# A change to a kernel

A Trainium2 kernel in Tile. Each change is traced through the code before it is run; then its result is given, and at the end why.

## The inputs

From the reference program:

~~~python
D_MODEL = 1024
BATCH = 1
SEQ = 2048
DEPTH = 1
RET_HEADS = 4
RET_DK = 64
RET_DV = 128
RET_CHUNK = 128
RET_ROPE_BASE = 10000.0
SWA_HEADS = 8
SWA_KV_HEADS = 2
SWA_HEAD_DIM = 64
SWA_GROUP = SWA_HEADS // SWA_KV_HEADS
WINDOW = 128
SWA_BLOCK = WINDOW
NUM_BUCKETS = 32
MAX_DISTANCE = 128
RET_QK = RET_HEADS * RET_DK
RET_V = RET_HEADS * RET_DV
SWA_Q = SWA_HEADS * SWA_HEAD_DIM
SWA_KV = SWA_KV_HEADS * SWA_HEAD_DIM
D_MIX = RET_V + SWA_Q
SPLIT_SIZES = (RET_QK, RET_QK, RET_V, RET_V, SWA_Q, SWA_KV, SWA_KV, SWA_Q)
D_IN = sum(SPLIT_SIZES)
NORM_EPS = 1e-6
GN_EPS = 1e-5
NEG_INF = -1e30
kernel_name = "hybrid_retention_swa_sink_layer"
_drawn_inputs = setup_inputs
def setup_inputs(seed: int = 0) -> dict:
    key = jax.random.key(seed)
    ks = jax.random.split(key, 9)
    f32 = jnp.float32
    x = jax.random.normal(ks[0], (BATCH, SEQ, D_MODEL), f32)
    norm_w = 1.0 + 0.02 * jax.random.normal(ks[1], (D_MODEL,), f32)
    w_in = jax.random.normal(ks[2], (D_MODEL, D_IN), f32) * D_MODEL ** -0.5
    ret_norm_w = 1.0 + 0.02 * jax.random.normal(ks[3], (RET_V,), f32)
    q_norm_w = 1.0 + 0.02 * jax.random.normal(ks[4], (SWA_HEAD_DIM,), f32)
    k_norm_w = 1.0 + 0.02 * jax.random.normal(ks[5], (SWA_HEAD_DIM,), f32)
    sinks = 0.5 * jax.random.normal(ks[6], (SWA_HEADS,), f32)
    rel_bias = 0.1 * jax.random.normal(ks[7], (NUM_BUCKETS, SWA_HEADS), f32)
    w_out = jax.random.normal(ks[8], (D_MIX, D_MODEL), f32) * D_MIX ** -0.5
    return {"x": x, "norm_w": norm_w, "w_in": w_in, "ret_norm_w": ret_norm_w,
            "q_norm_w": q_norm_w, "k_norm_w": k_norm_w, "sinks": sinks,
            "rel_bias": rel_bias, "w_out": w_out}
def setup_inputs(seed=0):
    import zlib
    import numpy as np
    out = dict(_drawn_inputs(seed))
    spreads = {}
    factors = {'norm_w': 3.249,
     'ret_norm_w': 7.665,
     'q_norm_w': 8.0,
     'k_norm_w': 8.0,
     'sinks': 8.0,
     'rel_bias': 8.0}
    for name, (base, spread) in spreads.items():
        noise = np.random.default_rng([zlib.crc32(name.encode()), seed]).standard_normal(out[name].shape)
        drawn = base * np.exp(spread * noise) if base else spread * noise
        out[name] = __import__('jax').numpy.asarray(drawn.astype(out[name].dtype))
    for name, factor in factors.items():
        out[name] = (out[name] * factor).astype(out[name].dtype)
    return out
~~~

## The kernel

This version passes the check below. Parts that the changes do not touch are left out, as marked.

~~~python
import bisect
import itertools
import numpy as np
import concourse.bass as bass
import concourse.tile as tile
from concourse import mybir
from concourse._compat import with_exitstack
from concourse.masks import make_identity
F32 = mybir.dt.float32
F32R = mybir.dt.float32r
I32 = mybir.dt.int32
AF = mybir.ActivationFunctionType
ALU = mybir.AluOpType
PSUM = bass.MemoryType.PSUM
DRAM = bass.MemoryType.DRAM
S, D = 2048, 1024
P = 128
NCH = S // P
NP = NCH // 2
KT = D // P
RH, RDK, RDV = 4, 64, 128
AH, KVH, HD = 8, 2, 64
GRP = AH // KVH
NEG = -1e30
NORM_EPS = 1e-6
GN_EPS = 1e-5
RSQRT_MAGIC = 1597463007.0
# ... lines 28 to 35 stand in the diff
class Turns:
    def __init__(self, many):
        groups = [range(p, min(p + many, NP)) for p in range(0, NP, many)]
        self.all = [(m, p) for step in STEPS for group in groups for m in step for p in group]
        self.at = {mp: i for i, mp in enumerate(self.all)}
        self.first = {m: min(self.at[m, p] for p in range(NP)) for m in range(1, 8)}
FOURS, THREES, TWOS = Turns(4), Turns(3), Turns(2)
OPENING = 4
# ... lines 44 to 50 stand in the diff
    def __init__(self, tag=None, shape=None, dtype=F32, name="", share=None, ap=None):
        self.tag, self.shape, self.dtype, self.name, self.share = tag, shape, dtype, name, share
        self.ap, self.left, self.end = ap, 0, 0.0
        self.writer, self.readers = None, []
    def __call__(self):
        return self.ap
class Part(Buf):
    def __init__(self, whole, of):
        super().__init__()
        self.whole, self.of = whole, of
    def __call__(self):
        return self.of(self.whole())
class Op:
    __slots__ = ("cost", "go", "bufs", "new", "due", "after", "left", "ready", "n", "end", "seen", "set", "label", "by")
class Program:
    def __init__(self, alloc, engines):
        self.ops, self.alloc, self.engines = [], alloc, engines
    def op(self, cost, go, r=(), w=(), due=0.0, table=None, label="", also=()):
        o = Op()
        o.cost, o.go, o.due, o.after, o.set, o.label = cost, go, due, [], table, label
        o.n, o.left, o.ready, o.end, o.seen, o.by = len(self.ops), 0, 0.0, 0.0, 0.0, None
        deps = set()
        for b in r:
            if b.writer is not None:
                deps.add(b.writer)
        for b in w:
            if b.writer is not None:
                deps.add(b.writer)
            deps.update(b.readers)
        for b in r:
            b.readers.append(o)
        for b in w:
            b.writer, b.readers = o, []
        o.bufs = list(dict.fromkeys((*r, *w, *also)))
        for b in o.bufs:
            b.left += 1
        o.new = [b for b in (*w, *also) if b.ap is None and b.tag]
        for d in deps:
            if d is not o:
                d.after.append(o)
                o.left += 1
        self.ops.append(o)
        return o
    def emit(self):
# ... lines 95 to 109 left out
        while done < count:
            best = None
            for e, found in avail.items():
                top = None
                base = free[e]
# ... lines 115 to 162 left out
            (s, _, _, o, wait), e = best
# ... lines 164 to 225 left out
def dve(n, two=False, lat=0.08):
    return (0.067 + n / 960, 0.067 + n / 960 + lat, two)
def act(n, more=0.0):
    return (0.094 + n / 1200 + more, 0.2 + n / 1200 + more, False)
def pool(n, two=True):
    return (0.05 + n * (2.34e-3 if two else 1.08e-3), 0.13 + n * (2.34e-3 if two else 1.08e-3), True)
def both(n):
    return {"V": dve(n, True)}
def small(n=1):
# ... lines 235 to 238 left out
def f32(n, count):
    t = count * (n / 600 + 0.01)
    return {"T": (t, t + 0.25, False)}
def turns(count):
    t = 0.109 * count
    return {"T": (t, t + 0.25, False)}
def dma(kb, issue=0.45):
    return {"Q": (kb / 310, 2.6, issue)}
# ... lines 247 to 261 left out
        self.order, self.engine = order, engine
# ... lines 263 to 266 left out
def layer(ctx, tc, xt, xfirst, xtok, nw, w_in, w_rn, qkw, sinks, biasg, rope, dmask, gpow, w_out, out):
    nc = tc.nc
    order = Order(tc)
    V, G, A, Q, T = (Engine(order, e) for e in (nc.vector, nc.gpsimd, nc.scalar, nc.sync, nc.tensor))
    const = ctx.enter_context(tc.tile_pool(name="const", bufs=1))
    sbuf = ctx.enter_context(tc.tile_pool(name="pool", bufs=1))
    little = ctx.enter_context(tc.tile_pool(name="small", bufs=SMALL))
    psum = ctx.enter_context(tc.tile_pool(name="psum", bufs=1, space=PSUM))
    dram = ctx.enter_context(tc.tile_pool(name="dram", bufs=1, space=DRAM))
# ... lines 276 to 284 left out
    def kb(name, share, dtype=F32):
        return Buf("k", None, dtype, name, share)
    def hb(name):
        return Buf("h", None, F32, name)
    def sb(name, shape):
        return Buf(name, shape, F32, name)
    def ps(share="rest", name="m"):
        return Buf("bank", None, F32, name, share)
# ... lines 293 to 297 left out
    def given(ap):
        return Buf(ap=ap)
    BESIDE = {"A": (0.4, 3.5, False)}
    def load(b, src, due, kbytes=256, to=lambda t: t, cost=None, also=(), of=lambda t: t):
        op(
            cost or dma(kbytes), lambda e: e.dma_start(to(b()), of(src())), [src], [b], due, label=f"load {b.name}",
            also=also,
        )
    def store(dst, b, due, kbytes=256, of=lambda t: t):
# ... lines 307 to 309 left out
    ident = fixed([P, P], "ident")
    nw_sb = fixed([P, KT], "nw_sb")
    wr = fixed([P, 4], "wr")
# ... lines 313 to 326 left out
    akv_rows = dram.tile([(NCH + 1) * P, 512], F32, name="aq1_dram")
    akv_dram = {c: Buf(name="aq1_dram", ap=akv_rows[(c + 1) * P : (c + 2) * P, :]) for c in range(-1, NCH)}
# ... lines 329 to 333 left out
    def rsqrt(eng, y, x, n, due, yb, xb, tag, cost=None):
# ... lines 335 to 343 left out
        for _ in range(3):
# ... lines 345 to 359 left out
    def split(raw, n, due, share, name, scale=None):
# ... lines 361 to 386 left out
    def combine(a, b, alu, n, due, place=None, share=None, name="", scale=None):
# ... lines 388 to 403 left out
    def weights(src, c0, n, scale, base, seq):
        W = {m: [None] * 4 for m in range(1, 8)}
        at = {m: base + seq.first[m] for m in W}
        col, cols = scale
        def raw(q, i, due):
# ... lines 409 to 414 left out
        def by(k):
            return (col, k) if k < cols else None
        def part(m, i, t, scale=None):
            W[m][i] = split(t, n, at[m] - 1.5 + 0.1 * i, "wh", "w", scale)
# ... lines 419 to 450 left out
    def blocks(src, base, seq, keep):
        B, held = {}, {}
# ... lines 453 to 472 left out
    def kept_blocks(base, seq):
        B = {}
        of = {
            1: lambda p: x_in(2 * p, 0), 2: lambda p: x_in(2 * p, 1), 4: lambda p: x_in(2 * p + 1, 1),
            5: lambda p: s_dram[0][p], 6: lambda p: s_dram[1][p], 7: lambda p: s_dram[2][p], 3: lambda p: s_dram[3][p],
        }
# ... lines 479 to 490 left out
    def opening():
        made = []
        for k in range(KT // 2):
            t, hi, lo = kb("x", "raw"), kb("x", "x", F32R), kb("x", "x", F32R)
            load(t, given(xfirst[k]), -4.95 + 0.1 * k)
            parts = []
# ... lines 497 to 511 left out
    turn = Buf(name="turn", ap=())
    def products(B, W, n, base, seq, sink, plus=None, opening=None):
        s, u, t, bank = {}, {}, {}, {}
        def passes(m, acc, xh, xl, cols, k, d, goes_on, parts, which):
            wh, wl = W[m][k]
            def go(e):
                for i in which:
                    a, b = ((xh, wh), (xh, wl), (xl, wh))[i]
                    e.matmul(
                        acc()[:, :n], a()[:, cols], b()[:, :n], start=(not goes_on and k == i == 0),
                        stop=(k == 3 and i == 2), skip_group_check=goes_on,
                    )
            pairs = ((parts[0], wh), (parts[0], wl), (parts[1], wh))
            reads = list(dict.fromkeys(b for i in which for b in pairs[i]))
            op(f32r(n, len(which)), go, reads, [acc, turn], d, label=f"product {m}", also=(xh, xl, wh, wl))
        for m, p in seq.all:
# ... lines 528 to 533 left out
                bank[p] = ps("first" if opening else "block", "acc")
            acc = bank[p]
# ... lines 536 to 551 left out
            def add(dst, a, acc=acc, due=d - 3):
                op(
                    {"V": dve(n)}, lambda e: e.tensor_tensor(dst()[:, :n], acc()[:, :n], a()[:, :n], ALU.add),
# ... lines 555 to 558 left out
                op(both(n), lambda e: e.tensor_tensor(dst(), dst(), a(), ALU.add), [dst, a], [dst], due, label="more")
# ... lines 560 to 585 left out
    def last_product(x, w, d, t, p):
        (xh, xl), n = x, 256
        for i in range(2):
            acc, c = ps("block", "acc"), slice(i * n, (i + 1) * n)
            for k in range(4):
                wh, wl = w[k]
                def go(e, acc=acc, c=c, wh=wh, wl=wl, k=k):
                    for j, (a, b) in enumerate(((xh, wh), (xh, wl), (xl, wh))):
                        e.matmul(
                            acc()[:, :n], a()[:, k * P : (k + 1) * P], b()[:, c], start=(k == j == 0),
                            stop=(k == 3 and j == 2),
                        )
# ... lines 598 to 600 left out
                {"V": dve(n)}, lambda e, r=r, acc=acc: e.tensor_tensor(r(), acc()[:, :n], r(), ALU.add), [acc, t], [r],
# ... lines 602 to 608 left out
    def norms(base, step):
# ... lines 610 to 620 left out
        due = base + step * NCH
        ms = sb("ms", [P, NCH])
# ... lines 623 to 638 left out
    def retention(at):
        dm = kb("dm", "ret")
        load(dm, given(dmask.rearrange("p h i -> p (h i)")), at(0) - 4)
        state = None
        st = None
        for c in range(NCH):
# ... lines 645 to 652 left out
            load(v1, aq_dram[1][c], due - 3, 128, also=(v,), of=lambda t: t[:, 256:512])
            for j, r in enumerate((rstd_all, rsq_all)):
                def go(e, rp=rp, j=j, r=r, c=c):
                    t = rp().rearrange("p (s c) -> p s c", s=2)[:, :, j * P : (j + 1) * P]
                    e.activation(t, t, AF.Copy, scale=r()[:, c : c + 1])
                op({"A": act(256, 0.09)}, go, [rp, r], [rp], due - 2, label="scale rope")
            tcos, tsin, qk = kb("tcos", "ret"), kb("tsin", "ret"), kb("qk", "ret")
            for i, t in enumerate((tcos, tsin)):
                def go(e, t=t, i=i, a=a, rp=rp):
                    h = "p (h c) -> p h c"
                    e.tensor_tensor(
                        t().rearrange(h, h=2),
                        a().rearrange(h, h=2),
                        rp().rearrange("p (s c) -> p s c", s=2)[:, i : i + 1, :].to_broadcast([P, 2, 256]),
                        ALU.mult,
                    )
                op(both(512), go, [a0, a1, rp], [t], due, label="rotary", also=(a,))
            for i, alu in enumerate((ALU.subtract, ALU.add)):
                def go(e, i=i, alu=alu, tcos=tcos, tsin=tsin, qk=qk):
                    r = "p (h a f) -> p h a f"
                    x, y = (tcos, tsin) if i == 0 else (tsin, tcos)
                    e.tensor_tensor(
                        qk().rearrange("p (a b f) -> p a b f", b=2, f=32)[:, :, i, :],
                        x().rearrange(r, h=2, f=32)[:, 0],
                        y().rearrange(r, h=2, f=32)[:, 1],
                        alu,
                    )
                op(both(256), go, [tcos, tsin], [qk], due + 0.1, label="rotary sum")
            pt, qkT = ps(), kb("qkT", "ret")
            def go(e, pt=pt, qk=qk):
                for i in range(4):
                    e.transpose(pt()[:, i * P : (i + 1) * P], qk()[:, i * P : (i + 1) * P], ident())
            op(turns(4), go, [qk, ident], [pt], due + 0.2, "small", label="turn qk")
            op({"A": act(512)}, lambda e, pt=pt, qkT=qkT: e.activation(qkT(), pt(), AF.Copy), [pt], [qkT], due + 0.3,
               label="qkT")
            halves = (slice(0, 64), slice(64, 128))
# ... lines 689 to 712 stand in the diff
                    {"V": dve(256)},
                    lambda e, sT=sTs[i], pro=pros[i], i=i: e.tensor_tensor(
                        sT(), pro()[:, 256:512], dm()[:, i * 256 : (i + 1) * 256], ALU.mult
                    ),
                    [pros[i], dm], [sTs[i]], due + 0.5, label="decay",
                )
            def go(e, pros=pros, sTs=sTs, v=v, c=c):
                for pr in range(2):
                    for i in range(2):
                        h, s = 2 * pr + i, slice(pr * P, (pr + 1) * P)
                        e.matmul(
                            pros[i]()[:, s], sTs[i]()[:, s], v()[:, h * P : (h + 1) * P], start=(c == 0 and pr == 0),
                            stop=(pr == 1), skip_group_check=True,
                        )
            op(
                f32(P, 4), go, [*sTs, v0, v1], pros, due + 0.6, "small",
                label="outputs", also=(v,),
            )
            if c < NCH - 1:
                pkv, new = ps(), hb("state")
                def go(e, pkv=pkv, qk=qk, v=v):
                    for h in range(RH):
                        r = slice((h % 2) * 64, (h % 2) * 64 + 64)
                        e.matmul(
                            pkv()[r, (h // 2) * P : (h // 2 + 1) * P], qk()[:, 256 + h * 64 : 256 + (h + 1) * 64],
                            v()[:, h * P : (h + 1) * P], start=True, stop=True,
                        )
                op(f32(P, 2.5), go, [qk, v0, v1], [pkv], due - 1.0, "columns", label="update", also=(v,))
                if c == 0:
                    op(
                        {"V": dve(256)}, lambda e, new=new, pkv=pkv: e.tensor_copy(new(), pkv()[:, 0:256]),
                        [pkv], [new], due + 0.6, label="state",
                    )
                else:
                    def go(e, new=new, pkv=pkv, state=state):
                        for pr in range(2):
                            s = slice(pr * P, (pr + 1) * P)
                            e.scalar_tensor_tensor(
                                new()[:, s], state()[:, s], gp()[:, pr : pr + 1], pkv()[:, s],
                                op0=ALU.mult, op1=ALU.add,
                            )
                    op({"V": (0.52, 0.6, False)}, go, [pkv, state, gp], [new], due + 0.6, label="state")
                state = new
            ro = kb("ro", "ret")
            for i in range(2):
                def go(e, ro=ro, pro=pros[i], i=i):
                    by = "p (a b d) -> p a b d"
                    e.activation(
                        ro().rearrange(by, a=2, b=2)[:, :, i, :], pro()[:, 0:256].rearrange("p (a d) -> p a d", a=2), AF.Copy
                    )
# ... lines 763 to 766 left out
            def go(e, st=st, ro=ro, c=c):
                for h in range(RH):
                    e.bn_stats(st()[:, c % NORMED, h, :], ro()[:, h * P : (h + 1) * P])
# ... lines 770 to 772 left out
    def group_norm(st, ros, due):
        n = NORMED * RH
        msum, mdif, vsum, rg, nmu = (sb(t, [P, n]) for t in ("msum", "mdif", "vsum", "rg", "nmu"))
        sv = lambda i: st().rearrange("p c h s -> p (c h) s")[:, :, i]
        for go, r, w in (
            (lambda e: e.tensor_tensor(mdif(), sv(1), sv(4), ALU.subtract), [st], [mdif]),
            (lambda e: e.tensor_tensor(vsum(), sv(2), sv(5), ALU.add), [st], [vsum]),
            (lambda e: e.tensor_tensor(msum(), sv(1), sv(4), ALU.add), [st], [msum]),
            (lambda e: e.scalar_tensor_tensor(mdif(), mdif(), 0.25, mdif(), op0=ALU.mult, op1=ALU.mult), [mdif], [mdif]),
            (
                lambda e: e.tensor_scalar(vsum(), vsum(), 1.0 / RDV, GN_EPS, op0=ALU.mult, op1=ALU.add),
                [vsum], [vsum],
            ),
            (lambda e: e.tensor_tensor(vsum(), vsum(), mdif(), ALU.add), [vsum, mdif], [vsum]),
        ):
            op(small(), go, r, w, due, label="group norm")
        rsqrt("V", rg, vsum, n, due, rg, vsum, "rgn")
        op(
            small(), lambda e: e.scalar_tensor_tensor(nmu(), msum(), -0.5, rg(), op0=ALU.mult, op1=ALU.mult),
            [msum, rg], [nmu], due, label="group norm",
        )
        for c, ro in ros:
            def go(e, ro=ro, c=c):
                for h in range(RH):
                    hs, k = slice(h * P, (h + 1) * P), c % NORMED * RH + h
                    e.activation(ro()[:, hs], ro()[:, hs], AF.Identity, scale=rg()[:, k : k + 1], bias=nmu()[:, k : k + 1])
            op({"A": (1.55, 1.65, False)}, go, [ro, rg, nmu], [ro], due + 0.5, label="normalise")
            store(ro_dram[c], ro, due + 0.6)
    def window(at):
        nsnk = fixed([P, AH], "nsnk")
        op(small(), lambda e: e.tensor_scalar(nsnk(), snk(), -1.0, None, op0=ALU.mult), [snk], [nsnk], at(0) - 4)
        op(
            small(),
            lambda e: e.scalar_tensor_tensor(wqk(), wq()[:, 0, :], -(HD**-0.5), wq()[:, 1, :], op0=ALU.mult, op1=ALU.mult),
            [wq], [wqk], at(0) - 4,
        )
        bias_t = [[], []]
# ... lines 810 to 823 stand in the diff
            a, b = kb("aq", "att"), sb("akv", [P, P])
            load(a, aq_dram[0][c], at(c) - 4)
            load(b, aq_dram[1][c], at(c) - 4, 64, of=lambda t: t[:, :P])
# ... lines 827 to 880 stand in the diff
               label="so")
            store(so_dram[c + k], so, due + 2.2)
    def qk_sums(p, row, col, b, due):
        c = 2 * p + row
        m, o = ((512, 0), (128, 8))[col]
        sq, hs = kb("sq", "norm"), qk_batches[p >= FIRST_PAIRS][0]
        at = 2 * (p - FIRST_PAIRS * (p >= FIRST_PAIRS)) + row
        later = due + (22 if row + col == 0 else 3)
        op({"A": act(m)}, lambda e: e.activation(sq()[:, :m], b()[:, :m], AF.Square), [b], [sq], later, label="square qk")
        op(
            {"V": dve(m)},
            lambda e: e.tensor_reduce(
                hs()[:, at, o : o + m // HD], sq()[:, :m].rearrange("p (h d) -> p h d", d=HD), mybir.AxisListType.X, ALU.add
            ),
            [sq], [hs], later, label="sum qk",
        )
        if col == 1:
            op(
                {"A": act(128, 0.09)},
                lambda e: e.activation(b()[:, 128:256], b()[:, 128:256], AF.Copy, scale=rstd_all()[:, c : c + 1]),
                [b, rstd_all], [b], max(due + 1, 36), label="scale v",
            )
        store(aq_dram[col][c], b, due + 10)
    def qk_norms(i, due):
        hs, fac = qk_batches[i]
        c0, n = (0, 2 * FIRST_PAIRS) if i == 0 else (2 * FIRST_PAIRS, NCH - 2 * FIRST_PAIRS)
        flat = "p c h -> p (c h)"
        def by_token(t):
            return t()[:, c0 : c0 + n].unsqueeze(2).to_broadcast([P, n, 10])
        cost = {"G": (0.3 + n * 0.02, 0.36 + n * 0.02, True)}
        op(cost, lambda e: e.tensor_tensor(hs(), hs(), by_token(r2_all), ALU.mult), [hs, r2_all], [hs], due)
        op(
            cost, lambda e: e.tensor_scalar(hs(), hs(), 1.0, NORM_EPS, op0=ALU.mult, op1=ALU.add), [hs], [hs], due
        )
        fv, hv = (Part(t, lambda x: x.rearrange(flat)) for t in (fac, hs))
# ... lines 916 to 924 stand in the diff
            e.tensor_tensor(
                qn().rearrange(hd, d=HD), a().rearrange(hd, d=HD), fac()[:, 0:8].unsqueeze(2).to_broadcast([P, 8, HD]),
                ALU.mult,
            )
        op(both(512), go, [a, facs], [qn], due, label="qn")
        def go(e):
            for g in range(KVH):
                e.scalar_tensor_tensor(
                    kn()[:, g * HD : (g + 1) * HD], b()[:, g * HD : (g + 1) * HD], fac()[:, 8 + g : 9 + g],
                    wqk(), op0=ALU.mult, op1=ALU.mult,
                )
        op({"V": (0.4, 0.48, True)}, go, [b, facs, wqk], [kn], due, label="kn")
        pk, pq = ps(), ps()
        op(
            turns(1), lambda e: e.transpose(pk()[:, 0:P], kn(), ident()), [kn, ident], [pk], due + 0.2, "small",
            label="turn k",
        )
        def go(e):
            for i in range(4):
                e.transpose(pq()[:, i * P : (i + 1) * P], qn()[:, i * P : (i + 1) * P], ident())
        op(turns(4), go, [qn, ident], [pq], due + 0.2, "small", label="turn q")
        qT = kb("qT", "att")
        def go(e):
            b4 = ks_t().rearrange("p (b t) -> p b t", t=P)
            e.activation(
                b4[:, 1:3, :] if slot == 0 else b4[:, 0:4:3, :],
                pk()[:, 0:P].unsqueeze(1).to_broadcast([P, 2, P]), AF.Copy,
            )
        op({"A": act(256)}, go, [pk], [ks_t], due + 0.3, label="ks")
        op({"A": act(512)}, lambda e: e.activation(qT(), pq(), AF.Copy), [pq], [qT], due + 0.35, label="qT")
# ... lines 955 to 1005 stand in the diff
            pm, own = pms[g], owns[g]
            pp, pT = ps(), kb("pT", "att")
# ... lines 1008 to 1020 stand in the diff
        op(
            small(), lambda e: e.tensor_tensor(es(), nm(), nsnk(), ALU.subtract), [*nms, nsnk], [es], due + 1.2,
            label="sink", also=(nm,),
        )
        op({"A": act(8)}, lambda e: e.activation(es(), es(), AF.Exp), [es], [es], due + 1.6, "exp", label="exp sink")
        def go(e):
            e.tensor_tensor(es(), den(), es(), ALU.add)
            e.reciprocal(rden_all[c](), es())
        op(small(2), go, [es, *dens], [es, rden_all[c]], due + 1.8, label="denominator", also=(den,))
        return pTs, owns, own_parts
    mixes = {}
    def gate(n, c, due, g):
        o, pm = kb("go", "mix"), ps()
        load(o, (ro_dram, so_dram)[n][c], due - 4)
        op(
            {"A": act(512, 0.09)},
            lambda e: e.activation(g(), g(), AF.Silu, scale=rstd_all()[:, c : c + 1]),
            [g, rstd_all], [g], due - 1, "silu", label="silu",
        )
        if n == 0:
            op(
                both(512), lambda e: e.tensor_tensor(o(), o(), g(), ALU.mult), [g, o], [o], due,
                label="gate",
            )
        else:
            def go(e):
                gv = g().rearrange("p (m g d) -> p m g d", g=KVH, d=HD)
                rden = rden_all[c]().rearrange("p (m g) -> p m g", g=KVH).unsqueeze(3)
                e.tensor_tensor(gv, gv, rden.to_broadcast([P, GRP, KVH, HD]), ALU.mult)
            op(both(512), go, [g, rden_all[c]], [g], due, label="gate")
        t = o if n == 0 else g
        def go(e):
            for i in range(4):
                e.transpose(pm()[:, i * P : (i + 1) * P], t()[:, i * P : (i + 1) * P], ident())
        op(turns(4), go, [t, ident], [pm], due + 0.3, "small", label="turn gated")
# ... lines 1056 to 1059 left out
                {"V": dve(512)}, lambda e: e.tensor_tensor(o(), pm(), o(), ALU.mult), [pm, o], [o],
# ... lines 1061 to 1073 left out
    def residual(p, row, col, due):
        res = kb("res", "res")
# ... lines 1076 to 1083 left out
    def go(e):
        for _ in range(WARM):
            e.matmul(pw()[:, 0:256], none()[:, 0:P], none()[:, 0:256], start=True, stop=True)
    op({"T": (0.85 * WARM, 0.85 * WARM + 0.2, False)}, go, [none], [pw], -9, label="warm")
    once = fixed([P, 1], "once")
    op({"A": (1.7, 1.8, False)}, lambda e: e.activation(once(), none()[:, 0:1], AF.Copy), [none], [once], -9, label="table")
    op(
        dma(64), lambda e: e.dma_start(akv_dram[-1]()[:, 128:256], none()[:, 0:P]), [none], [akv_dram[-1]], 10,
        label="no values",
    )
    n7 = 7 * NP
    def small_loads(due):
        for t, src in ((gp, gpow), (wr, w_rn), (snk, sinks), (wq, qkw)):
            load(t, given(src), due, 16)
    small_loads(20)
    W2 = weights(w_in, 768, 512, (nw_sb, KT), 0, FOURS)
# ... lines 1100 to 1102 left out
    qk_norms(0, FOURS.first[3] + FIRST_PAIRS + 0.5)
    qk_norms(1, n7 + 0.5)
    W1 = weights(w_in, 0, 384, (nw_sb, KT), n7, TWOS)
# ... lines 1106 to 1109 left out
    W3 = weights(w_in, 1792, 512, (nw_sb, KT), 2 * n7, TWOS)
    B3 = kept_blocks(2 * n7, TWOS)
    products(B3, W3, 512, 2 * n7, TWOS, gates)
    W4 = weights(w_out, 0, 512, (wr, 4), 3 * n7, THREES)
    B4 = blocks(lambda p, q, due: mixes[p, q], 3 * n7, THREES, None)
    products(B4, W4, 512, 3 * n7, THREES, result, residual)
    prog.emit()
    layer.time = prog.time
WIN = (52.5, 5.6)
RET = (106.5, 2.8)
# ... lines 1120 to 1126 stand in the diff
    rq, rk, rv, rg, sq, sk, sv, sg = np.split(
        np.arange(2816), np.cumsum([256, 256, 512, 512, 512, 128, 128])
    )
    half = lambda a, h: a.reshape(RH, 2, 32)[:, h, :].ravel()
    pairs = lambda a: a.reshape(KVH, GRP, HD).transpose(1, 0, 2).ravel()
    return np.concatenate(
        [half(rq, 0), half(rk, 0), half(rq, 1), half(rk, 1), rv[:256], pairs(sq), sk, sv, rv[256:], rg, pairs(sg)]
    )
def _rows():
    swa = 512 + np.arange(512).reshape(KVH, GRP, HD).transpose(1, 0, 2).ravel()
    return np.concatenate([np.arange(512), swa])
def _constants():
    gamma = 1.0 - 2.0 ** (-5.0 - np.arange(RH))
    i = np.arange(P)
    inv = np.power(np.float32(10000.0), -np.arange(32, dtype=np.float32) / np.float32(32.0))
    ang = np.arange(S, dtype=np.float32)[:, None] * inv.astype(np.float32)[None, :]
    xi = gamma[None, :] ** (i[:, None] + 1.0)
    zeta = gamma[None, :] ** (P - 1.0 - i[:, None]) * RDK**-0.5
    dec = np.tile(np.concatenate([xi, zeta], axis=1), (NCH, 1))
    tab = [f(ang.astype(np.float64))[:, None, :] * dec[:, :, None] for f in (np.cos, np.sin)]
    rope = np.stack([t.reshape(NCH, P, 256) for t in tab], axis=2).astype(np.float32)
    tri = (i[None, :] >= i[:, None]).astype(np.float64)
    dmask = np.stack([tri * g ** (-float(P)) for g in gamma[[0, 2, 1, 3]]], axis=1).astype(np.float32)
    gc = gamma ** float(P)
    gpow = np.stack([np.repeat(gc[0:2], 64), np.repeat(gc[2:4], 64)], axis=1).astype(np.float32)
    return rope, dmask, gpow
def _bias_index():
    dist = np.arange(P)[:, None] + P - np.arange(2 * P)[None, :]
    n = np.maximum(dist, 0)
# ... lines 1156 to 1162 stand in the diff
    x, norm_w, w_in, ret_norm_w, q_norm_w, k_norm_w, sinks, rel_bias, w_out = (
        np.asarray(a) for a in (x, norm_w, w_in, ret_norm_w, q_norm_w, k_norm_w, sinks, rel_bias, w_out)
    )
    rope, dmask, gpow = _constants()
    idx = _bias_index()
    bias = np.where(idx[..., None] >= 0, rel_bias[np.maximum(idx, 0)], np.float32(NEG)).transpose(1, 0, 3, 2)
    by_head = lambda a, k: np.moveaxis(a.reshape(*a.shape[:k], KVH, GRP, *a.shape[k + 1 :]), k, k + 1)
    x2 = x.reshape(NCH, P, KT, P)
    given = {
        "xt": x2.transpose(0, 3, 2, 1).reshape(NCH, P, KT * P),
        "xfirst": x2[: 2 * OPENING : 2, :, : KT // 2].transpose(2, 3, 0, 1).reshape(KT // 2, P, OPENING * P),
        "xtok": x.reshape(NCH, P, D),
        "nw": norm_w.reshape(KT, P).T,
        "w_in": w_in[:, _columns()],
# ... lines 1177 to 1183 stand in the diff
        "w_out": w_out[_rows()],
    }
    nc = bacc.Bacc("TRN2", target_bir_lowering=False, num_devices=1)
    arrays, args = {}, []
    for name, shape in _SHAPES.items():
        a = np.ascontiguousarray(given[name])
        assert a.shape == shape and a.dtype == np.float32, name
        arrays[f"in_{name}"] = a
        args.append(nc.dram_tensor(f"in_{name}", shape, F32, kind="ExternalInput").ap())
    out = nc.dram_tensor("out_0", (NCH, P, D), F32, kind="ExternalOutput").ap()
# ... lines 1194 to 1196 left out
    return r.results[0]["out_0"].reshape(1, S, D)
~~~

## The check

Each version is built for the chip and then run in the instruction-level simulator with its race detector on. The run must end, and the outputs must be finite and agree with the reference within bounds. A version can fail by a data race, a semaphore race, a deadlock, NaN or inf, wrong values, a read of memory that it has not written, or a refusal by the build. The simulator fills memory that was never written with NaN and refuses most reads of bytes that still belong to an earlier tile. Tile gives a tile its slot at its first write; tiles of one tag take their slots in the order in which the code first writes them, while other ready work may be reordered; a deadlock over slots is found when the kernel is built.

## Change 1, to the kernel above

~~~diff
--- before.py
+++ after.py
@@ -28,8 +28,8 @@
 FIRST_PAIRS = 2
 NORMED = 4
 CAP = {"k": 93, "h": 6, "bank": 8}
-SMALL, COUNTS = 3, {"ms": 1, "rxt": 1, "rqk0t": 1, "rqk1t": 1, "vn": 2, "vs": 2, "va": 2}
-SHARE = {"x": 8, "raw": 38, "acc": 21, "wr": 20, "wh": 20, "att": 26, "ret": 14, "rin": 14, "gate": 4, "mix": 34, "norm": 6, "res": 6, "first": 5, "block": 3, "rest": 6}
+SMALL, COUNTS = 3, {"ms": 1, "rxt": 1, "rqk0t": 1, "rqk1t": 1}
+SHARE = {"x": 8, "raw": 38, "acc": 21, "wr": 20, "wh": 20, "att": 34, "ret": 14, "rin": 14, "gate": 4, "mix": 34, "norm": 6, "res": 6, "first": 5, "block": 3, "rest": 6}
 AHEAD_OF = {"x": 3.0, "wh": 8.0}
 AHEAD, SPARE, SPARED = 5.0, 3, ("raw", "wr")
 STEPS = ((1, 2), (6,), (5,), (7, 4), (3,))
@@ -44,7 +44,7 @@
 SEM = 0.06
 WARM = 4
 BACKLOG = 1.5
-CUTS = {"quarters": 1, "columns": 2, "both": 2}
+CUTS = {"eighths": 1, "columns": 2, "both": 2}
 ENDS = {"both": 1}
 CHANGE, SOONER, LATER, SETTLED = 0.2, 5.0, 2.0, 1.0
 class Buf:
@@ -689,24 +689,24 @@
             pros, sTs = [ps(), ps()], [hb("sT"), hb("sT")]
             def go(e, pros=pros, qkT=qkT, state=state):
                 for pr in range(2):
-                    for u, q in enumerate(halves):
+                    for u, q in enumerate(QUARTERS):
                         for i, r in enumerate(halves):
                             o = 256 + pr * P
                             e.matmul(
-                                pros[i]()[q, o : o + P], qkT()[r, o + u * 64 : o + u * 64 + 64],
+                                pros[i]()[q, o : o + P], qkT()[r, o + u * 32 : o + u * 32 + 32],
                                 qkT()[r, pr * P : (pr + 1) * P], start=True, stop=True,
                             )
                 for pr in range(2 if state else 0):
-                    for u, q in enumerate(halves):
+                    for u, q in enumerate(QUARTERS):
                         for i, r in enumerate(halves):
                             o = pr * P
                             e.matmul(
-                                pros[i]()[q, o : o + P], qkT()[r, o + u * 64 : o + u * 64 + 64], state()[r, o : o + P],
+                                pros[i]()[q, o : o + P], qkT()[r, o + u * 32 : o + u * 32 + 32], state()[r, o : o + P],
                                 start=(pr == 0), stop=False, skip_group_check=True,
                             )
             op(
                 f32(P, 2 if c == 0 else 4), go, [qkT] + ([state] if c else []), pros,
-                due + 0.4, "quarters", label="scores",
+                due + 0.4, "eighths", label="scores",
             )
             for i in range(2):
                 op(
@@ -810,14 +810,21 @@
         for k in (1, 0):
             for i in range(GRP):
                 b = kb("bias", "att")
-                load(b, given(biasg[:, k, i, :]), at(0) - 14 + 2 * i, 192, lambda t: t[:, 0:384])
+                load(b, given(biasg[:, k, i, :]), at(0) - 14 + 2 * i, 160, lambda t: t[:, 0:320])
                 op(
-                    {"A": act(384)}, lambda e, b=b: e.activation(b()[:, 0:384], b()[:, 0:384], AF.Copy, scale=-1.0),
+                    {"A": act(320)}, lambda e, b=b: e.activation(b()[:, 0:320], b()[:, 0:320], AF.Copy, scale=-1.0),
                     [b], [b], at(0) - 10 + 2 * i, label="bias",
                 )
                 bias_t[k].append(b)
         ks_t = kb("ks", "att")
         op({"G": (0.3, 0.4, True)}, lambda e: e.memset(ks_t()[:, 0:P], 0.0), [], [ks_t], at(0) - 4, label="no keys")
+        vds = []
+        for _ in range(2):
+            d = kb("vd", "att")
+            quarters = [Part(d, lambda t, r=r: t[r, :]) for r in QUARTERS]
+            for part in quarters[1:3]:
+                op({"G": (0.65, 0.75, True)}, lambda e, part=part: e.memset(part(), 0.0), [], [part], at(0) - 4, label="no vd", also=(d,))
+            vds.append((d, quarters))
         held = []
         for c in range(NCH):
             i = c >= 2 * FIRST_PAIRS
@@ -827,54 +834,52 @@
             fac = Part(qk_batches[i][1], lambda t, k=c - 2 * FIRST_PAIRS * i: t[:, k, :])
             held.append(attend(c, a, b, fac, qk_batches[i][1], at(c), bias_t[c > 0], ks_t, nsnk, held))
             if c % 2:
-                values(c - 1, held, at(c))
+                values(c - 1, held, at(c), *vds[c // 2 % 2])
                 held = []
-    def values_from(c, name, halves, due):
-        t = sb(name, [P, 2 * P])
+    def values_from(c, rows, part, whole, name, due):
+        first = c * P + rows
+        source = [akv_dram[k] for k in range(-1, NCH) if first < (k + 2) * P and first + P > (k + 1) * P]
+        src = akv_rows[first : first + P, 128:256].rearrange("(u p) d -> p u d", p=32)
+        op(
+            dma(64, 0.63), lambda e: e.dma_start(part().rearrange("p (u d) -> p u d", d=P), src), source, [part], due - 4,
+            label="load " + name, also=(whole,),
+        )
+    def values(c, held, due, d, differences):
+        n, s = kb("vn", "att"), kb("vs", "att")
         parts = []
-        for r, h in zip((L, H), halves):
-            part = Part(t, lambda t, r=r: t[r, :].rearrange("p (b d) -> p b d", b=2))
-            first = (c + 1) * P + h * 64
-            rows = akv_rows[first : first + P, 128:256].rearrange("(b p) d -> p b d", p=64)
-            source = [akv_dram[k] for k in range(-1, NCH) if first < (k + 2) * P and first + P > (k + 1) * P]
-            op(
-                dma(64, 0.63), lambda e, part=part, rows=rows: e.dma_start(part(), rows), source, [part], due - 4,
-                label="load " + name, also=(t,),
-            )
-            parts.append(part)
-        return t, parts
-    def values(c, held, due):
-        n, n_parts = values_from(c - 1, "vn", (0, 1), due)
-        s, s_parts = values_from(c, "vs", (1, 0), due)
-        d, d_parts = values_from(c, "va", (0, 2), due)
-        for r, a, b, whole in ((L, d_parts[0], n_parts[0], n), (H, d_parts[1], s_parts[1], s)):
-            op(
-                {"G": pool(256)}, lambda e, r=r, whole=whole: e.tensor_tensor(d()[r, :], d()[r, :], whole()[r, :], ALU.subtract),
-                [a, b], [a], due + 1, label="vd", also=(d, whole),
+        for k, (t, starts) in enumerate(((n, (0, 32, 64, 96)), (s, (32, 64, 96, 0)))):
+            for r, rows in zip(QUARTERS, starts):
+                parts.append(Part(t, lambda t, r=r: t[r, :]))
+                values_from(c + k, rows, parts[-1], t, t.name, due)
+        for k, (place, seen, whole) in enumerate(((differences[0], parts[0], n), (differences[3], parts[7], s))):
+            values_from(c + k, P, place, d, "vd", due)
+            op(
+                both(512), lambda e, place=place, seen=seen: e.tensor_tensor(place(), place(), seen(), ALU.subtract),
+                [place, seen], [place], due + 1, label="vd", also=(d, whole),
             )
         pavs = [ps(), ps()]
         own = held[0][1]
         def go(e):
             by = "p (i u q) -> p i u q"
             for k, whole in enumerate((n, s)):
-                for u in range(2):
+                for u in range(4):
                     for g, r in enumerate((L, H)):
                         e.matmul(
-                            pavs[k]()[r, :].rearrange(by, u=2, q=64)[:, :, u, :], whole()[:, u * P + g * 64 : u * P + g * 64 + 64],
-                            held[k][0][g]().rearrange(by, u=2, q=64)[:, :, u, :],
+                            pavs[k]()[r, :].rearrange(by, u=4, q=32)[:, :, u, :], whole()[:, u * P + g * 64 : u * P + g * 64 + 64],
+                            held[k][0][g]().rearrange(by, u=4, q=32)[:, :, u, :],
                             start=(u == 0), stop=False, skip_group_check=True,
                         )
-            for u in range(2):
-                for g, r in enumerate((L, H)):
+            for u in range(4):
+                for m, r in enumerate(QUARTERS):
                     for k, rows in enumerate((L, H)):
                         e.matmul(
-                            pavs[k]()[r, :].rearrange(by, u=2, q=64)[:, :, u, :],
-                            d()[rows, u * P + g * 64 : u * P + g * 64 + 64],
-                            own[g]()[rows, :].rearrange(by, u=2, q=64)[:, :, u, :],
+                            pavs[k]()[r, :].rearrange(by, u=4, q=32)[:, :, u, :],
+                            d()[rows, u * P + m * 32 : u * P + m * 32 + 32],
+                            own[m // 2]()[rows, :].rearrange(by, u=4, q=32)[:, :, u, :],
                             start=False, stop=True, skip_group_check=True,
                         )
-        reads = [*n_parts, *s_parts, *d_parts, *held[0][0], *held[1][0], *held[0][2], *held[1][2]]
-        op(f32(512, 3), go, reads, pavs, due + 2, "both", label="values", also=(n, s, d, *own))
+        reads = [*parts, *differences, *held[0][0], *held[1][0], *held[0][2], *held[1][2]]
+        op(f32(512, 2.5), go, reads, pavs, due + 2, "both", label="values", also=(n, s, d, *own))
         for k in range(2):
             so = kb("so", "att")
             op({"A": act(512)}, lambda e, so=so, k=k: e.activation(so(), pavs[k](), AF.Copy), [pavs[k]], [so], due + 2.1,
@@ -916,9 +921,10 @@
         rsqrt("G", fv, hv, 10 * n, due, fac, hs, f"rqk{i}", cost)
         op(cost, lambda e: e.tensor_tensor(fac(), fac(), by_token(rstd_all), ALU.mult), [fac, rstd_all], [fac], due)
     L, H = slice(0, 64), slice(64, 128)
+    QUARTERS = [slice(i * 32, i * 32 + 32) for i in range(4)]
     def attend(c, a, b, fac, facs, due, bias_t, ks_t, nsnk, held):
         slot = c % 2
-        x, first = (2, 64) if slot else (0, 0)
+        x, first = (4, 32) if slot else (0, 0)
         qn, kn = kb("qn", "att"), sb("kn", [P, P])
         hd = "p (h d) -> p h d"
         def go(e):
@@ -955,51 +961,53 @@
         nm, den, es = (sb(t, [P, AH]) for t in ("nm", "den", "es"))
         nms, dens = [], []
         pms = [kb("pm", "att") for _ in range(KVH)]
-        for t in range(2):
-            pls = [ps(), ps()]
-            later = due + 0.5 + 0.3 * t
-            def go(e, pls=pls, t=t):
-                for j in range(2):
-                    for u, q in enumerate((L, H)):
-                        for g, r in enumerate((L, H)):
-                            o, k = (2 * t + j) * P + u * 64, slot * 256 + u * 64
-                            e.matmul(
-                                pls[g]()[q, j * 192 : j * 192 + 192], qT()[r, o : o + 64], ks_t()[r, k : k + 192],
-                                start=True, stop=True,
-                            )
-            op(f32(192, 2.2), go, [qT, ks_t], pls, later, "quarters", label="logits")
-            for g in range(KVH):
-                later = due + 0.5 + 0.2 * (2 * t + g)
-                pl, lg, pm = pls[g], kb("lg", "att"), pms[g]
-                part = lambda x, t=t, g=g: x.rearrange("p (t j g) -> p t j g", t=2, j=2)[:, t, :, g]
-                nmp, denp = Part(nm, part), Part(den, part)
-                nms.append(nmp)
-                dens.append(denp)
-                def go(e, pl=pl, lg=lg, t=t, g=g):
-                    for j in range(2):
-                        i, o = 2 * t + j, slice(j * 192, j * 192 + 192)
-                        h = 2 * i + g
-                        e.tensor_tensor_reduce(
-                            lg()[:, o], pl()[:, o], bias_t[i]()[:, g * 192 : g * 192 + 192],
-                            1.0, nsnk()[:, h : h + 1], ALU.add, ALU.min, nm()[:, h : h + 1],
+        pls, weights_of = [ps(), ps(), ps()], {}
+        def go(e):
+            for step in range(GRP):
+                for u, q in enumerate(QUARTERS):
+                    for g, r in enumerate((L, H)):
+                        i = (step + 3 * g) % GRP
+                        bank, o = (g, i * 160) if i < 3 else (2, g * 160)
+                        e.matmul(
+                            pls[bank]()[q, o : o + 160], qT()[r, i * P + u * 32 : i * P + u * 32 + 32],
+                            ks_t()[r, slot * 256 + u * 32 : slot * 256 + u * 32 + 160], start=True, stop=True,
                         )
-                op(
-                    {"V": (0.69, 0.82, False)}, go, [pl, nsnk, bias_t[2 * t], bias_t[2 * t + 1]], [lg, nmp],
-                    later, label="bias", also=(nm,),
-                )
-                def go(e, lg=lg):
-                    l4 = lg()[:, 0:384].rearrange("p (j b k) -> p j b k", j=2, b=3)
-                    e.tensor_tensor(l4[:, :, x, :], l4[:, :, 0, :], l4[:, :, 2, :], ALU.min)
-                op({"V": dve(128, True)}, go, [lg], [lg], later + 0.1, label="either")
-                def go(e, lg=lg, pm=pm, t=t, g=g):
-                    for j in range(2):
-                        i = 2 * t + j
-                        h = 2 * i + g
-                        e.activation(
-                            pm()[:, i * P : (i + 1) * P], lg()[:, j * 192 + first : j * 192 + first + P], AF.Exp, scale=-1.0,
-                            bias=nm()[:, h : h + 1], accum_out=den()[:, h : h + 1],
-                        )
-                op({"A": (0.78, 0.92, False)}, go, [lg, nmp], [pm, denp], later + 0.2, "exp", label="exp", also=(nm, den))
+        op(f32(160, 4), go, [qT, ks_t], pls, due + 0.5, "eighths", label="logits")
+        for bank, heads in enumerate(([(i, 0) for i in range(3)], [(i, 1) for i in range(3)], [(3, 0), (3, 1)])):
+            later, n = due + 0.5 + 0.2 * bank, len(heads)
+            pl, lg = pls[bank], kb("lg", "att")
+            part = lambda x, k=bank: x[:, k:6:2] if k < 2 else x[:, 6:8]
+            nmp, denp = Part(nm, part), Part(den, part)
+            nms.append(nmp)
+            dens.append(denp)
+            def go(e, pl=pl, lg=lg, heads=heads):
+                for j, (i, g) in enumerate(heads):
+                    h, o = 2 * i + g, slice(j * 160, j * 160 + 160)
+                    e.tensor_tensor_reduce(
+                        lg()[:, o], pl()[:, o], bias_t[i]()[:, g * 160 : g * 160 + 160],
+                        1.0, nsnk()[:, h : h + 1], ALU.add, ALU.min, nm()[:, h : h + 1],
+                    )
+            op(
+                {"V": (0.312 * n, 0.312 * n + 0.13, False)}, go, [pl, nsnk, *(bias_t[i] for i, _ in heads)], [lg, nmp],
+                later, label="bias", also=(nm,),
+            )
+            def go(e, lg=lg, n=n):
+                l4 = lg()[:, 0 : n * 160].rearrange("p (j b k) -> p j b k", j=n, b=5)
+                e.tensor_tensor(l4[:, :, x, :], l4[:, :, 0, :], l4[:, :, 4, :], ALU.min)
+            op({"V": dve(32 * n, True)}, go, [lg], [lg], later + 0.1, label="either")
+            out = [Part(pms[g], lambda t, i=i: t[:, i * P : (i + 1) * P]) for i, g in heads]
+            def go(e, lg=lg, heads=heads):
+                for j, (i, g) in enumerate(heads):
+                    h, o = 2 * i + g, j * 160 + first
+                    e.activation(
+                        pms[g]()[:, i * P : (i + 1) * P], lg()[:, o : o + P], AF.Exp, scale=-1.0,
+                        bias=nm()[:, h : h + 1], accum_out=den()[:, h : h + 1],
+                    )
+            op(
+                {"A": (0.39 * n, 0.39 * n + 0.14, False)}, go, [lg, nmp], [*out, denp], later + 0.2, "exp", label="exp",
+                also=(nm, den, *pms),
+            )
+            weights_of[bank] = out
         pTs, own_parts = [], []
         owns = [kb("own", "att") for _ in range(KVH)] if slot == 0 else held[0][1]
         for g in range(KVH):
@@ -1008,13 +1016,18 @@
             def go(e, pp=pp, pm=pm):
                 for j in range(GRP):
                     e.transpose(pp()[:, j * P : (j + 1) * P], pm()[:, j * P : (j + 1) * P], ident())
-            op(turns(4), go, [pm, ident], [pp], due + 1.3 + 0.3 * g, "small", label="turn weights")
+            op(
+                turns(4), go, [*weights_of[g], weights_of[2][g], ident], [pp], due + 1.3 + 0.3 * g, "small",
+                label="turn weights", also=(pm,),
+            )
             op({"A": act(512)}, lambda e, pT=pT, pp=pp: e.activation(pT(), pp(), AF.Copy), [pp], [pT], due + 1.4 + 0.3 * g,
                label="pT")
             r = (L, H)[slot]
             part = Part(own, lambda t, r=r: t[r, :])
             def go(e, pT=pT, part=part, r=r):
-                e.affine_select(part(), pT()[r, :], [[0, GRP], [0, 2], [1, 64]], ALU.is_ge, 0.0, base=0, channel_multiplier=-1)
+                e.affine_select(
+                    part(), pT()[r, :], [[0, GRP], [0, 4], [1, 32]], ALU.is_ge, 0.0, base=32 * slot, channel_multiplier=-1
+                )
             op({"G": (0.61, 0.7, True)}, go, [pT], [part], due + 1.5 + 0.3 * g, label="own", also=(own,))
             pTs.append(pT)
             own_parts.append(part)
@@ -1120,7 +1133,7 @@
 GATE = (150.0, 1.2)
 _SHAPES = {
     "xt": (NCH, P, KT * P), "xfirst": (KT // 2, P, OPENING * P), "xtok": (NCH, P, D), "nw": (P, KT), "w_in": (D, 2816), "w_rn": (P, 4),
-    "qkw": (P, 2, HD), "sinks": (P, AH), "biasg": (P, 2, GRP, 384), "rope": (NCH, P, 2, 256),
+    "qkw": (P, 2, HD), "sinks": (P, AH), "biasg": (P, 2, GRP, 320), "rope": (NCH, P, 2, 256),
     "dmask": (P, RH, P), "gpow": (P, 2), "w_out": (D, D),
 }
 def _columns():
@@ -1156,7 +1169,7 @@
     large = 16 + (np.log(np.maximum(n, 1) / 16.0) / np.log(8.0) * 16).astype(np.int64)
     bucket = np.where((dist >= 0) & (dist < P), np.where(n < 16, n, np.minimum(large, 31)), -1)
     first = np.where(np.arange(2 * P)[None, :] < P, -1, bucket)
-    return np.stack([np.concatenate([b[:64, :192], b[64:, 64:]]) for b in (first, bucket)])
+    return np.stack([np.concatenate([b[u : u + 32, u : u + 160] for u in range(0, P, 32)]) for b in (first, bucket)])
 def kernel(x, norm_w, w_in, ret_norm_w, q_norm_w, k_norm_w, sinks, rel_bias, w_out):
     import concourse.bacc as bacc
     from concourse.bass_utils import run_bass_kernel_spmd
@@ -1177,7 +1190,7 @@
         "w_rn": ret_norm_w.reshape(4, P).T,
         "qkw": np.broadcast_to(np.stack([q_norm_w, k_norm_w]), (P, 2, HD)),
         "sinks": np.broadcast_to(by_head(sinks, 0).ravel(), (P, AH)),
-        "biasg": by_head(bias, 2).reshape(P, 2, GRP, 384),
+        "biasg": by_head(bias, 2).reshape(P, 2, GRP, 320),
         "rope": rope,
         "dmask": dmask,
         "gpow": gpow,
~~~

### Trace

1. Hunks in order.
- `COUNTS` loses `vn`, `vs`, `va`; share `att` 26 to 34; `CUTS` key `quarters` becomes `eighths`.
- Retention scores: outputs in four 32-partition `QUARTERS` of `pros[i]`, stationary width 32.
- Bias tiles 384 to 320 columns; two lasting `vd` tiles, quarters 1 and 2 memset.
- `values_from` and `values`: one DMA per 32-partition quarter, four column blocks `u`; new matmul loops into `pavs`.
- `attend`: `x, first = (4, 32)`; three logit banks, 160 keys per query quarter; `pm` written through `Part`s.
- `affine_select` pattern and `base=32 * slot`.
- Host: `biasg` width 320, windows `b[u : u + 32, u : u + 160]`.

2. Retention. `QUARTERS` is assigned in `layer` beside `L, H` and read in closures that run at `prog.emit()`, or in `window`, whose call is left out but which also needs `attend`, defined just after. For pr=1, u=3: the stationary is `qkT[r, 480:512]`, the output is `pros[i][96:128, 384:512]`. All four quarters are written. State matmuls: `start=(pr == 0)` on each u. The Trainium skill, PSUM — Partial Sum Buffer, states that a first matmul clears bits only in the quadrants it writes. Each quadrant is cleared once at pr=0, and pr=1 overwrites columns 128:256 with clear bits. The later `outputs` matmuls accumulate on 0:256. Row halves i=0 and 1 go to different tiles `pros[i]`, so among the score and state matmuls no bank sees two row tiles.

3. Key windows. `ks_t` blocks of 128: slot 0 writes blocks 1 and 2, slot 1 writes blocks 0 and 3. Even c reads columns u*32 to u*32+160 of blocks 0,1 (previous, current); odd c adds 256, blocks 2,3. Last read: 256+96+160 = 512, inside the tile. Query 32u+j needs keys 32u+j+1 to 32u+j+128 of the 256, so local columns j+1 to j+128, at most 159. The host slice matches, and `bias` is (128, 2, 8, 160), reshaped to 320 = 2*160.

4. Logit banks. `i = (step + 3 * g) % GRP`.
- step 0: g0 i=0 into bank 0 offset 0; g1 i=3 into bank 2 offset 160.
- step 1: g0 i=1 into bank 0; g1 i=0 into bank 1.
- step 2: g0 i=2 into bank 0 columns 320:480; g1 i=1 into bank 1.
- step 3: g0 i=3 into bank 2 offset 0; g1 i=2 into bank 1.

Bank 0 is written only with rows `L`, bank 1 only with rows `H`. Every matmul has `start=True, stop=True`, so cleared bits cost no data. Widths 480, 480 and 320 fit 512.

5. Does bank 2 take writes from two row tiles? `pls[2]` is written at step 0 with `qT()[H, ...]` and `ks_t()[H, ...]` (row tile 64), and at step 3 with `qT()[L, ...]` (row tile 0). Both cover quadrants 0 to 3 of the same bank, columns 160:320 and 0:160. The Trainium skill, PSUM — Partial Sum Buffer, warns that different row tiles may not access one bank at once, that software must synchronise them, and that different columns of one bank and quadrant still collide. Both writes sit in a single `go`, on TensorE, with queue order alone between them; Tile adds only queue order for two TensorE instructions. The old code gave each row half its own `pls[g]`.

6. How far apart are they? Matmuls are numbered 8*step + 2u + g. Quadrant u of bank 2 gets number 2u+1 (H) and number 24+2u (L). The Trainium skill, TensorE: Matmul & The Clock Gate, says matmuls start and end in program order and overlap across tiles. Number 24 (L, quadrant 0) uses the same array tile as numbers 8 and 16, which come after number 1, so real overlap in time is unlikely. No semaphore states that order, though, and a detector that asks for a wait between row tiles on one bank finds none. The suspicion stays open.

7. Softmax parts. `part` gives `nm` columns 0,2,4, then 1,3,5, then 6:8; `h = 2 * i + g` yields the same sets. The `either` op folds block 4 into block 0 for slot 0 (window 0:128) and block 0 into block 4 for slot 1 (window 32:160). Blocks 0 and 4 are valid for k > j and k <= j, so they do not overlap. Masked entries are +1e30 after the scale of -1, and `min` picks the valid one. `weights_of[g]` plus `weights_of[2][g]` cover the four column blocks of `pm` before the transposes.

8. Masks. Slot 0: `pT` rows 0:32 are the folded block; keys with k <= j belong to block 4. The select value is j - channel, keeping k <= j on rows 0:32, and also some entries on rows 32:64 never, since j - p < 0 there; those get fill 0. Slot 1: rows 96:128 are folded. With the channel counted from the slice start, p' = 32+k gives 32 + j - p' = j - k. The old pattern `[1, 64]` with base 0 on `H` only gives k <= j if the channel counts that way. Rows 64:96 pass unmasked, value 32+j-p' > 0.

9. Value rows. `akv_rows` row (c+1)*128 starts chunk c. For `n` (k=0): first = c*128 + 32r, block u adds 32u, so partition 32r+p holds row c*128 + 32(r+u) + p, window block r. For `s` (chunk c+1): quarters 0 to 2 start at 32, 64, 96 (blocks 1 to 3 plus one, that is window blocks 1,2,3), and the window 32:160 puts blocks 1,2,3,4 on quarters 0 to 3. Quarter 3 holds block 0, corrected by `differences[3]` = block 4 minus block 0. Last trip, c=14, k=1: first = 15*128+128 = 2048, end 2176 = 17*128, in bounds. Trip c=0 reads rows 0:128, written by `no values`.

10. `vd` use. Rows `L` of `d` are quarter 0 (difference) and quarter 1 (memset 0); rows `H` are quarter 2 (memset 0, cancelling the unmasked rows of step 8) and quarter 3. `differences` in `reads` carries the memsets and the reuse every second pair. Subtractions start both inputs at partition 0 or both at 96. Is the first write of `d` allocated? `also=(d,)` puts it in `o.new`. In the final loop, k selects both row half and bank `pavs[k]`. All quadrants were cleared at u=0 and columns set by the first loop, so the 32-wide outputs add.

11. Share `att`: 8 bias, `ks`, 2 `vd` are lasting, 11 tiles, and the share grows by 8. The scheduler lines in `emit` are left out, so the count cannot be closed.

12. Weighing. Indices, masks and accumulation bits trace correctly. The one open item is bank 2 of the logits, written from row tiles `H` and `L` with no wait between; it arises on every chunk from c=0 if the detector counts it, while the 23-matmul spacing may let it through. A PSUM bank conflict is forecast, with a pass as the close alternative.

Verdict before the run: it fails with a data race (chance of passing: 45 in 100).

### Result

The version failed with a data race.

~~~text
PsumBankConflict: PSUM bank conflict (core 0): PE WRITE(m_1910) and the earlier PE WRITE(m_1910) both use PSUM bank 5, partitions 0-31, and nothing orders them: the earlier instruction is PE instruction #683 and engine PE is only synchronized with PE instructions through #669. PSUM collision: two Tensor Engine matmuls from different row tiles (stationary operands at SBUF partitions 64 and 0, tiling mode 64x32) write the same PSUM bank quadrant (partitions 0-31 and 0-31) without ordering. The PE array runs different row tiles of one tiling mode concurrently; on trn2 this is NRT error 1004 (PSUM_COLLISION) at 4 or more fp32 columns per matmul and silently wrong sums at 1-2 columns.
Prior Instruction I-1912 :  PE Matmult out=[dt.float32@m_1910_set+160:[[512, 32], [1, 160]]] in=[dt.float32@ks_123_set+32768:[[512, 64], [1, 160]], dt.float32@qT_1883_set+33152:[[512, 64], [1, 32]]] start_tensor_calc=True stop_tensor_calc=True tile_size=(64, 32) tile_position=(64, 0) 
Current Instruction I-1935 :  PE Matmult out=[dt.float32@m_1910_set:[[512, 32], [1, 160]]] in=[dt.float32@ks_123_set:[[512, 64], [1, 160]], dt.float32@qT_1883_set+384:[[512, 64], [1, 32]]] start_tensor_calc=True stop_tensor_calc=True tile_size=(64, 32) tile_position=(0, 0) 
~~~

## Trying a fix

Step 5 of the trace found this fault. The message's m_1910 is `pls[2]`: I-1912, row tile 64, writes from column 160 with `qT()[H, ...]`, and I-1935, row tile 0, writes from column 0 with `qT()[L, ...]`. Both use partitions 0-31 of bank 5, and PE is synchronised only through #669, before #683.

~~~diff
--- before.py
+++ after.py
@@ -962,20 +962,20 @@
         nms, dens = [], []
         pms = [kb("pm", "att") for _ in range(KVH)]
-        pls, weights_of = [ps(), ps(), ps()], {}
-        def go(e):
-            for step in range(GRP):
-                for u, q in enumerate(QUARTERS):
-                    for g, r in enumerate((L, H)):
-                        i = (step + 3 * g) % GRP
-                        bank, o = (g, i * 160) if i < 3 else (2, g * 160)
-                        e.matmul(
-                            pls[bank]()[q, o : o + 160], qT()[r, i * P + u * 32 : i * P + u * 32 + 32],
-                            ks_t()[r, slot * 256 + u * 32 : slot * 256 + u * 32 + 160], start=True, stop=True,
-                        )
-        op(f32(160, 4), go, [qT, ks_t], pls, due + 0.5, "eighths", label="logits")
-        for bank, heads in enumerate(([(i, 0) for i in range(3)], [(i, 1) for i in range(3)], [(3, 0), (3, 1)])):
+        pls, weights_of = [ps() for _ in range(4)], {}
+        for t in range(2):
+            def go(e, t=t):
+                for j in range(2):
+                    for u, q in enumerate(QUARTERS):
+                        for g, r in enumerate((L, H)):
+                            i, o = 2 * t + j, j * 160
+                            e.matmul(
+                                pls[2 * t + g]()[q, o : o + 160], qT()[r, i * P + u * 32 : i * P + u * 32 + 32],
+                                ks_t()[r, slot * 256 + u * 32 : slot * 256 + u * 32 + 160], start=True, stop=True,
+                            )
+            op(f32(160, 2), go, [qT, ks_t], pls[2 * t : 2 * t + 2], due + 0.5 + 0.3 * t, "eighths", label="logits")
+        for bank, heads in enumerate([[(2 * t, g), (2 * t + 1, g)] for t in range(2) for g in range(KVH)]):
             later, n = due + 0.5 + 0.2 * bank, len(heads)
             pl, lg = pls[bank], kb("lg", "att")
-            part = lambda x, k=bank: x[:, k:6:2] if k < 2 else x[:, 6:8]
+            part = lambda x, k=bank: x[:, k // 2 * 4 + k % 2 : k // 2 * 4 + 4 : 2]
             nmp, denp = Part(nm, part), Part(den, part)
             nms.append(nmp)
@@ -1018,5 +1018,5 @@
                     e.transpose(pp()[:, j * P : (j + 1) * P], pm()[:, j * P : (j + 1) * P], ident())
             op(
-                turns(4), go, [*weights_of[g], weights_of[2][g], ident], [pp], due + 1.3 + 0.3 * g, "small",
+                turns(4), go, [*weights_of[g], *weights_of[2 + g], ident], [pp], due + 1.3 + 0.3 * g, "small",
                 label="turn weights", also=(pm,),
             )
~~~

Banks 0 and 2 of `pls` now take only row half `L`, banks 1 and 3 only `H`, so no logit bank sees two row tiles. Each logits operation claims two banks instead of three, though four may live together, and a fourth `lg` tile is needed per chunk. The 160-key windows and 32-row quarters stay. The remaining risk is a different emission order in `emit`, partly left out, or a hidden fault in `values`, whose indices were recounted without one. Chance of passing: 83 in 100.

The patched version passed the check.

The pass confirms that the bank conflict is gone and that no further fault shows; the patched version was not run on a chip. The patch cures the fault by placement, with no wait added. It gives up the packing of the logits into three banks and the rotation `(step + 3 * g) % GRP`, and takes a fourth `lg` tile per chunk. The other printed row-half loops, in `retention` and `values`, already keep one row half per bank, so the code shows no other place to mend.

## Why change 1 failed

The rule is in the message and in step 5: different row tiles of one tiling mode must not access one bank and quadrant at once, disjoint columns do not help, and software must synchronise them.

Before the change, `pls[g]` gave each row half its own bank, so no order between row tiles was needed.

Harm on a chip is unclear. Matmuls start and end in program order, as step 6 says, so writes this far apart may never overlap.

The trace in hindsight. Steps 4 and 5 decided it and hold: the list of banks per step, and the two row tiles in `pls[2]` with queue order alone between them. Step 6 rightly numbered the pair 1 and 24 for quadrant 0. One numbered step is false in part: step 11 calls all 8 bias tiles lasting, but `bias_t[c > 0]` reads the four of `bias_t[0]` only at c=0, so 7 of its 11 tiles last; the verdict did not rest on it. The result settles the doubt of steps 6 and 12: spacing does not count as ordering for the detector. The patched version leaves the `values`, `affine_select` and `SHARE` lines alone and passes in the simulator. That supports step 8's channel counting, inferred from the old pattern, and shows that the share of step 11, whose count rested on the left-out `emit` lines, is enough for the patched version. Step 2 also rested on the left-out call of `window`.

To carry over. When matmul outputs are repacked into fewer PSUM tiles, list for each tile the start partition and the height of the stationary operand of every matmul that writes it. Two row tiles of one tiling mode writing one bank and quadrant need separate tiles, or a wait or an explicit drain between them, whatever their columns; the detector does not count distance in the queue. In `values` the matmuls over all 128 rows and those over a row half write the same `pavs[k]` with no wait between them, but in different tiling modes, and the patched version passed.
